# A change to a kernel

A Trainium2 kernel in Tile for eight cores. Each change is traced through the code before it is run; then its result is given, and at the end why.

## The inputs

From the reference program:

~~~python
D_MODEL = 1024
BATCH = 1
SEQ = 1024
DEPTH = 1
CHUNK = 64
EPS = 1e-6
SB_HEADS = 8
SB_HEAD_DIM = 64
SB_WIDTH = SB_HEADS * SB_HEAD_DIM
SB_BLOCK = 128
DN_HEADS = 4
DN_HEAD_DIM = 128
DN_WIDTH = DN_HEADS * DN_HEAD_DIM
CONV_WIDTH = 4
DN_CHUNK = CHUNK
ADA_SCALE = 0.3
IN_SIZES = [SB_WIDTH] * 4 + [DN_WIDTH] * 4 + [DN_HEADS] * 2 + [D_MODEL] * 2
IN_COLS = sum(IN_SIZES)
IN_SPLITS = [int(s) for s in np.cumsum(IN_SIZES)[:-1]]
kernel_name = "hybrid_stickbreak_gated_deltanet_block"
_drawn_inputs = setup_float32
def setup_float32(seed: int = 0) -> dict:
    key = jax.random.key(0)
    ks = jax.random.split(key, 16)
    f32 = jnp.float32
    D = D_MODEL
    nrm = lambda k, shape, s: jax.random.normal(k, shape, f32) * s
    dt = jnp.exp(jax.random.uniform(ks[10], (DEPTH, DN_HEADS), f32, math.log(1e-3), math.log(1e-1)))
    return {
        "x": nrm(ks[0], (BATCH, SEQ, D), 1.0),
        "c": nrm(ks[1], (BATCH, D), 1.0),
        "ada_w": nrm(ks[2], (DEPTH, D, 3 * D), ADA_SCALE * D ** -0.5),
        "ada_b": nrm(ks[3], (DEPTH, 3 * D), 0.02),
        "norm_g": 1.0 + nrm(ks[4], (DEPTH, D), 0.02),
        "w_in": nrm(ks[5], (DEPTH, D, IN_COLS), D ** -0.5),
        "sb_q_g": 1.0 + nrm(ks[6], (DEPTH, SB_HEAD_DIM), 0.02),
        "sb_k_g": 1.0 + nrm(ks[7], (DEPTH, SB_HEAD_DIM), 0.02),
        "conv_w": nrm(ks[8], (DEPTH, CONV_WIDTH, 3 * DN_WIDTH), CONV_WIDTH ** -0.5),
        "dn_a_log": jnp.log(jax.random.uniform(ks[9], (DEPTH, DN_HEADS), f32, 1.0, 16.0)),
        "dn_dt_bias": dt + jnp.log(-jnp.expm1(-dt)),
        "dn_norm_g": 1.0 + nrm(ks[11], (DEPTH, DN_HEAD_DIM), 0.02),
        "w_branch_sb": nrm(ks[12], (DEPTH, SB_WIDTH, D), SB_WIDTH ** -0.5),
        "w_branch_dn": nrm(ks[13], (DEPTH, DN_WIDTH, D), DN_WIDTH ** -0.5),
        "w_out": nrm(ks[14], (DEPTH, D, D), D ** -0.5),
    }
def setup_float32(seed=0):
    import zlib
    import numpy as np
    out = dict(_drawn_inputs(seed))
    spreads = {}
    factors = {'ada_b': 6.337,
     'norm_g': 8.0,
     'sb_q_g': 8.0,
     'sb_k_g': 8.0,
     'dn_a_log': 6.049,
     'dn_dt_bias': 2.745,
     'dn_norm_g': 8.0}
    for name, (base, spread) in spreads.items():
        noise = np.random.default_rng([zlib.crc32(name.encode()), seed]).standard_normal(out[name].shape)
        drawn = base * np.exp(spread * noise) if base else spread * noise
        out[name] = __import__('jax').numpy.asarray(drawn.astype(out[name].dtype))
    for name, factor in factors.items():
        out[name] = (out[name] * factor).astype(out[name].dtype)
    return out
def setup_inputs():
    return {k: jnp.asarray(v).astype(jnp.bfloat16) for k, v in setup_float32(0).items()}
~~~

## The kernel

This version passes the check below. Parts that the changes do not touch are left out, as marked.

~~~python
import random
import numpy as np
import ml_dtypes
import concourse.bass as bass
from concourse import mybir
from concourse.libnrt import PhysicalAddress, get_dma_mask_from_physical, logical_to_physical_core_id
F32 = mybir.dt.float32
BF = mybir.dt.bfloat16
AF = mybir.ActivationFunctionType
OP = mybir.AluOpType
AX = mybir.AxisListType
GROUPS = [list(range(8))]
P = 128
def input_shard_spec():
    ax = ("core_a", "core_b", "hbm")
# ... lines 16 to 86 stand in the diff
    masks = []
    for l in range(7):
        b = 1 << l
        same = (i[:, None] // (2 * b)) == (i[None, :] // (2 * b))
        low = ((i[:, None] // b) % 2 == 1) & ((i[None, :] // b) % 2 == 0)
        masks.append((same & low).astype(np.float32))
# ... lines 93 to 104 left out
def kernel(tc, ins, outs):
# ... lines 106 to 113 left out
    cbf_d = nc.inline_tensor(cbf, name="cbf")
    cf_d = nc.inline_tensor(cf, name="cf32")
# ... lines 116 to 129 stand in the diff
        SP = mybir.EngineType.SP
        PE = mybir.EngineType.PE
        DVE = mybir.EngineType.DVE
# ... lines 133 to 151 left out
        xt = [T([P, 1024], BF, f"xt{i}") for i in range(4)]
# ... lines 153 to 189 left out
        onesb = cb[:, P:2 * P]
# ... lines 191 to 211 left out
        hm = T([P, 8, 516], BF, "hm")
# ... lines 213 to 224 left out
        def prange(m, pst, xs, dst, base, dve=1):
            tp = pst([P, 2, 512], BF, name="tp")
            for kk_ in range(2):
                k = 2 * m + kk_
                for q in range(4):
                    nc.tensor.transpose(tp[:, kk_, q * P:(q + 1) * P], xs[q][:, k * P:(k + 1) * P], ident)
            for kk_ in range(2):
                k = 2 * m + kk_
                if kk_ == 0 or m == 3:
                    nc.vector.tensor_scalar(out=dst[:, k, base:base + 512], in0=tp[:, kk_, :], scalar1=mod[:, 1, k:k + 1],
                                            scalar2=mod[:, 0, k:k + 1], op0=OP.mult, op1=OP.add)
                else:
                    nc.scalar.activation(dst[:, k, base:base + 512], tp[:, kk_, :], AF.Identity, scale=mod[:, 1, k:k + 1], bias=mod[:, 0, k:k + 1])
        xhh = T([3, 1024], BF, "xhh")
        gqk = T([64, 1], F32, "gqk")
        gb = T([P, 1024], F32, "gb")
# ... lines 241 to 252 left out
        eg = T([P, 512], F32, "eg")
# ... lines 254 to 265 left out
        be = T([P, 4], F32, "be")
# ... lines 267 to 269 left out
        rqs = T([P, 8], F32, "rqs")
        vzf = T([P, 8, P], BF, "vzf")
# ... lines 272 to 278 stand in the diff
        ng = sm1T[:, 0:8]
        ce = T([P, 8], F32, "ce")
        nc.scalar.activation(ce[:], sm1T[:, 8:16], AF.Exp, scale=-1.0)
        nc.vector.tensor_scalar_add(ce[:], ce[:], 1.0)
        nc.vector.reciprocal(ce[:], ce[:])
# ... lines 284 to 290 stand in the diff
        mloc = T([P, 3], F32, "mloc")
        nc.vector.tensor_tensor(out=mloc[:], in0=mp[:], in1=sm1T[:, 16:19], op=OP.add)
        mall = T([P, 8, 3], F32, "mall")
        gather(mall[:], mloc[:], **AGP)
# ... lines 295 to 304 stand in the diff
        sqstat(0, 2)
        sqstat(0, 3)
        rstd(0, 4)
        for i in (0, 1, 3):
            nc.vector.tensor_scalar_mul(xt[i][:], xt[i][:], rs[:, i:i + 1])
        nc.scalar.activation(xt[2][:], xt[2][:], AF.Identity, scale=rs[:, 2:3])
        junkh = wk.tile([3, 1024], BF, name="junkh", tag="w", bufs=2)
# ... lines 312 to 315 left out
        nc.vector.tensor_copy(smT[:], smq[:, 0:15])
        dg = T([P, 12, P], BF, "dg")
        for s in (1, 0, 2):
            for j in range(4):
# ... lines 320 to 332 stand in the diff
            nc.vector.tensor_copy(zf[:, 2 * g:2 * g + 2, :], fr["zb", g][:])
        def f_ba():
            ba = zf[:, :, 128:136]
            nc.vector.tensor_copy(beta[:], ba[:, :, bass.ds(head, 1)].rearrange("p c o -> p (c o)"))
            nc.vector.tensor_copy(av[:], ba[:, :, bass.ds(head + 4, 1)].rearrange("p c o -> p (c o)"))
# ... lines 338 to 353 left out
        def f_beta():
# ... lines 355 to 361 stand in the diff
        def f_hh():
            nc.vector.tensor_tensor(out=hh[:], in0=fr["tph"][:, :, 0:3], in1=mod[:, 3, :].unsqueeze(2).broadcast_to([P, 8, 3]), op=OP.mult)
# ... lines 364 to 370 stand in the diff
            if s == 2:
                nc.scalar.copy(pT[s][:, 4:516], pps[s][:])
# ... lines 373 to 385 stand in the diff
        def act_t(s):
            sg = wk.tile([P, 512], F32, name="sgc", tag="t512", bufs=3)
            nc.scalar.activation(sg[:], pps[s][:], AF.Tanh, scale=0.5)
            sgs_[s] = sg
        def act_m(s):
            nc.vector.scalar_tensor_tensor(out=cT[s][:], in0=sgs_[s][:], scalar=1.0, in1=pps[s][:], op0=OP.add, op1=OP.mult)
        trlf = trl[:].rearrange("p c i -> p (c i)")
        def f_trl():
# ... lines 394 to 411 stand in the diff
            nc.vector.tensor_scalar_add(rk[:], fr["kqn"][:], 4e-6)
# ... lines 413 to 419 stand in the diff
            fr["sgz"] = wk.tile([P, 4, P], F32, name="sgz", tag="t512", bufs=3)
            nc.scalar.activation(fr["sgz"][:], zf[:, :, 0:128], AF.Tanh, scale=0.5)
        M = T([P, 4, P], BF, "M")
        def f_m(c):
            nc.vector.scalar_tensor_tensor(out=M[:, c, :], in0=fr["kk"][:, c, :], scalar=bb[:, c:c + 1], in1=E[:, c, :], op0=OP.mult, op1=OP.mult)
        sbs = {}
        hv = hall[:].rearrange("p (h q) k i -> p q k h i", q=2)
        def proj_pieces(q):
# ... lines 428 to 434 stand in the diff
            def sq():
# ... lines 436 to 444 stand in the diff
                nc.scalar.copy(qS[:, q * 512:q * 512 + 512], v["qk"][64:128, :])
            def lns():
                v["rks"] = wk.tile([64, 512], F32, name="rks", tag="t512", bufs=3)
                v["rqt"] = wk.tile([P, 4], F32, name="rqt")
                nc.scalar.activation(v["rks"][:], v["kns"][:], AF.Ln, bias=eps[0:64])
                nc.scalar.activation(v["rqt"][:], v["qns"][:], AF.Ln, bias=eps[:])
# ... lines 451 to 453 left out
            def kfin():
                nc.vector.tensor_scalar_mul(rqs[:, q * 4:q * 4 + 4], v["rqt"][:], -0.125)
# ... lines 456 to 462 stand in the diff
                nc.scalar.copy(vzf[:, q * 4:q * 4 + 4, :], v["vz"][:])
            return dict(qk=qk, sq=sq, kn=kn, qcopy=qcopy, lns=lns, exps=exps, kfin=kfin, vz=vz, vcopy=vcopy)
        osb = T([P, 8, 64], BF, "osb")
        sgm = T([P, 16, P], BF, "sgm")
        st = {}
        kpb = [T([P, 1025], F32, f"kp{i}") for i in range(3)]
        for i in range(3):
# ... lines 470 to 476 stand in the diff
            st[j, "wtp"] = wtp
        def p_wc(j, a):
            e = min(a + 4, j + 1)
# ... lines 480 to 486 stand in the diff
        def p_os(j):
            nc.vector.tensor_mul(osb[:, (j % 4) * 2 + j // 4, :], st[j, "ov"][:], zS[:, j, :])
        dgt = T([P, 8, P], BF, "dgt")
# ... lines 490 to 503 stand in the diff
        wb2, wo = [None], [None, None]
# ... lines 505 to 507 left out
        def load_wo(g):
# ... lines 509 to 516 stand in the diff
            gather(hall[:].rearrange("p r k i -> p r (k i)"), hw[:].rearrange("p k i -> p (k i)"), **AGP)
            gated_loads()
        add("hw", "DVE", 0.45, lambda: nc.vector.tensor_copy(hw[:], hm[:, :, bass.ds(head * 128 + 4, 128)]), bias=99)
# ... lines 520 to 522 left out
        add("tph", "PE", 0.25, f_tph, deps=["xhh"], alloc=("W", "tph"))
        add("hh", "DVE", 0.25, f_hh, deps=["tph", "modh"], uses=["tph"])
# ... lines 525 to 562 left out
        G2 = [P, 2, P]
        idb = ident.unsqueeze(1).broadcast_to(G2)
        Tm, Um, Ys, tl = [None, None], [None, None], [None, None], {}
# ... lines 566 to 571 left out
            add(f"B0{g}", "DVE", 0.2, lambda g=g: b_0(g), deps=[f"M{2 * g}", f"M{2 * g + 1}"])
# ... lines 573 to 579 stand in the diff
            Um[g] = wk.tile(G2, BF, name="Um", tag=f"Um{g}")
            nc.vector.tensor_tensor(out=Um[g][:], in0=idb, in1=tl["b0", g][:], op=OP.subtract)
        def t_0(g):
            Tm[g] = wk.tile(G2, BF, name="Tm", tag=f"Tm{g}")
            nc.vector.tensor_tensor(out=Tm[g][:], in0=idb, in1=B[0][:, 2 * g:2 * g + 2, :], op=OP.subtract)
        def y_c(l, g):
            Ys[g] = wk.tile(G2, BF, name="Y", tag=f"Y{g}")
# ... lines 587 to 595 left out
        for g in range(2):
# ... lines 597 to 599 left out
            for l in range(1, 7):
# ... lines 601 to 606 left out
                if l < 6:
                    add(f"tm{l}{g}", "PE", 2 * U1, lambda l=l, g=g: mm2(("t", l, g), lambda c: Ys[g][:, c, :], lambda c: Tm[g][:, c, :]),
                        deps=[f"Y{l}{g}", f"T{l - 1}{g}", f"um{l}{g}"], alloc=("A", f"t{l}{g}"))
                    add(f"T{l}{g}", "DVE", 0.34, lambda l=l, g=g: t_a(l, g), deps=[f"tm{l}{g}"], uses=[f"t{l}{g}"])
                    last.append(f"tm{l}{g}")
                add(f"U{l}{g}", "DVE", 0.34, lambda l=l, g=g: u_a(l, g), deps=[f"um{l}{g}"], uses=[f"u{l}{g}"])
        kv = T([P, 4, 2, P], BF, "kv", tag="xt3")
# ... lines 614 to 620 stand in the diff
            return lambda c: t_[:, c * P:(c + 1) * P]
# ... lines 622 to 624 left out
        add("be", "DVE", 0.08, lambda: nc.vector.scalar_tensor_tensor(out=be[:], in0=ec[:, 0, :], scalar=-1.0, in1=bb[:], op0=OP.mult, op1=OP.mult), deps=["ec", "bb"])
        add("zs2", "DVE", 0.6, lambda: nc.vector.scalar_tensor_tensor(out=zs[:], in0=fr["sgz"][:], scalar=1.0, in1=zf[:, :, 0:128], op0=OP.add, op1=OP.mult), deps=["sgz"], uses=["sgz"])
# ... lines 627 to 631 left out
        add("ktm", "PE", 4 * U1, lambda: tr4("ktp", c4(kT)), deps=["m1"], alloc=("A", "ktp"))
        add("kv0", "DVE", 0.6, lambda: nc.vector.tensor_tensor(out=kv[:, :, 0, :], in0=tl["ktp"][:], in1=bc(be[:]), op=OP.mult), deps=["ktm", "be"], uses=["ktp"])
        add("Kt", "DVE", 0.6, lambda: nc.vector.tensor_tensor(out=Kt[:], in0=tl["ktp"][:], in1=bc(ec[:, 1, :]), op=OP.mult), deps=["ktm", "ec"], uses=["ktp"])
        add("vtm", "PE", 4 * U1, lambda: tr4("vtp", c4(vT)), deps=["m2"], alloc=("A", "vtp"))
        add("kv1", "DVE", 0.6, lambda: nc.vector.tensor_tensor(out=kv[:, :, 1, :], in0=tl["vtp"][:], in1=bc(br[:]), op=OP.mult), deps=["vtm", "br"], uses=["vtp"])
        add("etm", "PE", 4 * U1, lambda: tr4("etp", lambda c: Em[:, c, :]), deps=["Em"], alloc=("A", "etp"))
        def f_ets():
            tl["ETs"] = T([P, 512], BF, "ETs", tag="B0")
# ... lines 640 to 659 stand in the diff
        add("rq0", "DVE", 0.08, lambda: nc.vector.tensor_scalar_add(rq[:], tl["qn"][:], 4e-6), deps=["qnm"], uses=["qn"])
        add("rq1", "POOL", 1.0, lambda: nc.gpsimd.tensor_tensor(out=rq[:], in0=rq[:], in1=mhalf[:, 0:4], op=OP.pow), deps=["rq0"])
# ... lines 662 to 668 left out
        WU = T([P, 4, 2, P], BF, "WU", tag="xt2")
# ... lines 670 to 680 stand in the diff
                nc.tensor.matmul(tl["ba", g][:, 0, c, :], WU[:, h_, 0, :], Kt[:, h_, :], start=True, stop=False)
                nc.tensor.matmul(tl["ba", g][:, 0, c, :], ident, dgl[:, h_, :], start=False, stop=True)
        S = [None] * 5
        def f_s1():
            S[1] = T([P, P], BF, "S1")
            nc.scalar.copy(S[1][:], tl["ba", 0][:, 1, 0, :])
        dgl = T([P, 4, P], BF, "dgl")
        add("dgl", "POOL", 1.1, lambda: nc.gpsimd.tensor_tensor(out=dgl[:], in0=ident.unsqueeze(1).broadcast_to([P, 4, P]), in1=bc(ec[:, 2, :]), op=OP.mult), deps=["ec"])
        def f_at(g):
            if g == 0:
                nc.vector.tensor_copy(AT[:, 0:2, :], tl["ba", 0][:, 0])
# ... lines 692 to 697 left out
        for g in range(2):
            add(f"wpm{g}", "PE", 4 * U1, lambda g=g: f_wp(g), deps=[f"U6{g}", "kv0", "kv1"], alloc=("A", f"wp{g}"))
            if g == 0:
                add("WU0", "ACT", 0.5, lambda: nc.scalar.copy(WU[:, 0:2], tl["wp", 0][:]), deps=["wpm0"], uses=["wp0"])
            else:
                add("WU1", "DVE", 0.6, lambda: nc.vector.tensor_copy(WU[:, 2:4], tl["wp", 1][:]), deps=["wpm1"], uses=["wp1"])
            add(f"bam{g}", "PE", 6 * U1, lambda g=g: f_ba(g), deps=[f"WU{g}", "Kt", "dgl"], alloc=("A", f"ba{g}"))
        add("S1", "ACT", 0.25, f_s1, deps=["bam0"], uses=["ba0"])
        for g in range(2):
            add(f"AT{g}", "ACT" if g else "DVE", 0.33, lambda g=g: f_at(g), deps=[f"bam{g}"], uses=[f"ba{g}"])
        add("Bc0", "ACT", 0.4, lambda: f_bc(0), deps=["bam0", "egm", "gps", "S1"], uses=["ba0"])
# ... lines 709 to 715 stand in the diff
            nc.vector.tensor_tensor(out=S[c + 1][:], in0=tl["s", c][:], in1=tl["Bc"][:, c, :], op=OP.add)
        for c in range(1, 4):
            add(f"sm{c}", "PE", U1, lambda c=c: f_sp(("s", c), AT[:, c, :], S[c][:]), deps=[f"AT{c // 2}", f"S{c}"], alloc=("A", f"s{c}"))
# ... lines 719 to 725 stand in the diff
        add("Qh", "DVE", 0.62, lambda: nc.vector.tensor_tensor(out=Qh[:].rearrange("p c i -> p (c i)"), in0=qe[:], in1=tl["qp"][:].rearrange("p c i -> p (c i)"), op=OP.add),
            deps=["qpm", "qe"], uses=["qp"])
# ... lines 728 to 733 left out
        def f_dn(c):
# ... lines 735 to 741 stand in the diff
            osq = wk.tile([P, P], F32, name="osq")
# ... lines 743 to 745 left out
        for c in range(4):
            if c < 3:
                add(f"dm{c}", "PE", U1, lambda c=c: f_sp(("d", c), AT[:, c, :], D[c][:]), deps=[f"D{c}", f"AT{c // 2}"], alloc=("A", f"d{c}"))
# ... lines 749 to 755 left out
        add("fo1", "POOL", 1.0, lambda: nc.gpsimd.tensor_tensor(out=fo[:], in0=fo[:], in1=mhalf[:, 0:4], op=OP.pow), deps=["fo0"])
# ... lines 757 to 762 left out
        ydT = T([P, 8, P], BF, "ydT", tag="xt1")
# ... lines 764 to 774 stand in the diff
        add("dtm", "PE", 8 * U1, f_dt, deps=["rdn"], alloc=("A", "dtp"))
        add("dT", "DVE", 0.45, lambda: nc.vector.tensor_scalar_mul(dT[:], tl["dtp"][:], smT[:, 14:15]), deps=["dtm"], uses=["dtp"])
        for ct in range(8):
            g, c = ct // 4, ct % 4
            add(f"yd{ct}", "PE", 4 * U1, lambda ct=ct: d_y(ct), deps=["dT"] + ([f"yd{ct - 1}"] if ct else []), uses=[f"ydp{g}"] if c else [], alloc=None if c else ("A", f"ydp{g}"))
            if c == 3:
                add(f"ydT{g}", "DVE", 0.62, lambda g=g: nc.vector.tensor_tensor(out=ydT[:, 4 * g:4 * g + 4, :], in0=tl["yd", g][:], in1=sgm[:, 8 + 4 * g:12 + 4 * g, :], op=OP.mult),
                    deps=[f"yd{ct}", f"sgm{2 + g}"], uses=[f"ydp{g}"])
        for q in range(2):
            p_ = proj_pieces(q)
            for k in range(4):
# ... lines 786 to 792 stand in the diff
            add(f"lns{q}", "ACT", 0.7, p_["lns"], deps=[f"kn{q}", "Tln"], uses=[f"kns{q}", f"qns{q}"], alloc=("t512", f"rks{q}"))
            add(f"exps{q}", "ACT", 0.65, p_["exps"], deps=[f"lns{q}"], uses=[f"rks{q}"])
            add(f"kf{q}", "DVE", 0.75, p_["kfin"], deps=[f"exps{q}", "gqk"], uses=[f"qk{q}", f"rks{q}"])
            add(f"vc{q}", "ACT", 0.5, p_["vcopy"], deps=[f"vz{q}3"], uses=[f"vz{q}"])
# ... lines 797 to 804 left out
        def f_sgs():
            tl["sgs"] = wk.tile([P, 8, 64], F32, name="sgs", tag="t512", bufs=3)
            nc.scalar.activation(tl["sgs"][:], vzf[:, :, 64:128], AF.Sigmoid)
        add("sgs", "ACT", 0.5, f_sgs, deps=["Tsig", "vc0", "vc1"], alloc=("t512", "sgs"))
        add("zS", "POOL", 1.1, lambda: nc.gpsimd.tensor_tensor(out=zS[:], in0=vzf[:, :, 64:128], in1=tl["sgs"][:], op=OP.mult), deps=["sgs"], uses=["sgs"])
        kpn = [0]
        def b_z(j, a):
            n = P * (j + 1)
            m = min(512, n - a)
# ... lines 814 to 820 stand in the diff
            n = P * (j + 1)
            m = min(512, n - a)
            nc.scalar.activation(st[j][:, 1024 - n + a:1024 - n + a + m], st[j, a][:, 0:m], AF.Sigmoid, scale=rqs[:, j:j + 1])
        def b_scan(j, hi, lo):
            kp = st[j]
            o = 1024 - P * (j + 1)
            nc.vector.tensor_tensor_scan(out=kp[:, o + lo:o + hi][:, ::-1], data0=kp[:, o + lo:o + hi][:, ::-1], data1=sbmask[:, o + lo:o + hi][:, ::-1],
                                         initial=kp[:, o + hi:o + hi + 1], op0=OP.mult, op1=OP.max)
        def b_w(j):
            n = P * (j + 1)
            kp, o = st[j], 1024 - n
            st[j, "w"] = wk.tile([P, 1024], BF, name="w", tag="w")
            nc.gpsimd.tensor_tensor(out=st[j, "w"][:, 0:n], in0=kp[:, o + 1:1025], in1=kp[:, o:1024], op=OP.subtract)
        for j in range(7, -1, -1):
# ... lines 835 to 843 left out
            for hi in range(n, 0, -256):
                lo = max(0, hi - 256)
# ... lines 846 to 849 left out
            add(f"wt{j}", "PE", (j + 1) * U1 * 1.3, lambda j=j: p_wt(j), deps=[f"w{j}"], uses=[f"wk{j}"], alloc=("W", f"wtp{j}"), alloc2=("wT", f"wTk{j}"))
            ws = []
            for a in range(0, j + 1, 4):
                ws.append(f"wc{j}{a}")
                add(ws[-1], "ACT", 0.1 + min(4, j + 1 - a) * 0.09, lambda j=j, a=a: p_wc(j, a), deps=[f"wt{j}"], uses=[f"wtp{j}", f"wTk{j}"])
            add(f"ov{j}", "PE", (j + 1) * U1, lambda j=j: p_ov(j), deps=ws + ["vc0", "vc1"], uses=[f"wTk{j}"], alloc=("A", f"ov{j}"))
            add(f"os{j}", "DVE", 0.16, lambda j=j: p_os(j), deps=[f"ov{j}", "zS"], uses=[f"ov{j}"])
# ... lines 857 to 875 stand in the diff
        add("sT", "ACT", 0.45, lambda: nc.scalar.copy(sT[:], tl["stp"][:]), deps=["stm"], uses=["stp"])
        for ct in range(8):
            g, c = ct // 4, ct % 4
            add(f"ys{ct}", "PE", 4 * U1, lambda ct=ct: s_y(ct), deps=["sT"] + ([f"ys{ct - 1}"] if ct else []), uses=[f"ysp{g}"] if c else [], alloc=None if c else ("A", f"ysp{g}"))
            if c == 3:
                add(f"ysT{g}", "DVE", 0.62, lambda g=g: nc.vector.tensor_tensor(out=ysT[:, 4 * g:4 * g + 4, :], in0=tl["ys", g][:], in1=sgm[:, 4 * g:4 * g + 4, :], op=OP.mult),
                    deps=[f"ys{ct}", f"sgm{g}"], uses=[f"ysp{g}"])
                add(f"yT{g}", "DVE", 0.35, lambda g=g: nc.vector.tensor_tensor(out=ysT[:, 4 * g:4 * g + 4, :], in0=ysT[:, 4 * g:4 * g + 4, :], in1=ydT[:, 4 * g:4 * g + 4, :], op=OP.add),
                    deps=[f"ysT{g}", f"ydT{g}"])
# ... lines 885 to 891 stand in the diff
            tl["tmp", n] = wk.tile([P, 256], F32, name="tmp", tag="t512", bufs=3)
            nc.vector.tensor_tensor(out=tl["tmp", n][:], in0=tl["fp", n][:], in1=gb[:, 256 * n:256 * n + 256], op=OP.mult)
        for n in range(4):
            for k in (0, 4):
                add(f"fp{n}{k}", "PE", 8 * U1, lambda n=n, k=k: f_fp(n, k), deps=["wo1", f"yT{k // 4}"] + ([f"fp{n}0"] if k else []), uses=[f"fpp{n}"] if k else [],
                    alloc=None if k else ("A", f"fpp{n}"))
            add(f"tmp{n}", "DVE", 0.37, lambda n=n: f_tmp(n), deps=[f"fp{n}4", f"gb{n // 2}"], uses=[f"fpp{n}"], alloc=("t512", f"tmpk{n}"))
# ... lines 899 to 906 stand in the diff
        def physical(logical, node):
# ... lines 908 to 923 left out
~~~

## The check

Each version is built for the chip and then run in the instruction-level simulator with its race detector on. The run must end, and the outputs must be finite and agree with the reference within bounds. A version can fail by a data race, a semaphore race, a deadlock, NaN or inf, wrong values, a read of memory that it has not written, or a refusal by the build. The simulator fills memory that was never written with NaN and refuses most reads of bytes that still belong to an earlier tile. Tile gives a tile its slot at its first write; tiles of one tag take their slots in the order in which the code first writes them, while other ready work may be reordered; a deadlock over slots is found when the kernel is built.

## Change 1, to the kernel above

~~~diff
--- before.py
+++ after.py
@@ -16,71 +16,104 @@
     return {"ada_w": (None, None, ax), "ada_b": (None, ax)}
 class _Plan:
     LAT = 0.25
-    def __init__(self, bufs, start, seed=200842, noise=4.0, hold=8.0):
+    def __init__(self, bufs, start, seeds=(), hold=4.0):
         self.bufs, self.start, self.t, self.used = bufs, start, {}, {}
-        self.rng, self.noise, self.hold = random.Random(seed), noise, hold
-    def add(self, name, eng, dur, fn, deps=(), uses=(), alloc=None, alloc2=None, ready=0.0, bias=0.0):
+        self.seeds, self.hold = seeds, hold
+    def add(self, name, eng, dur, fn, deps=(), uses=(), alloc=None, alloc2=None, ready=0.0, bias=0.0, spare=0):
         assert name not in self.t, name
         alloc = [a for a in (alloc, alloc2) if a]
         uses = tuple(uses) + tuple(a[1] for a in alloc)
-        self.t[name] = dict(n=name, e=eng, d=dur, f=fn, deps=tuple(deps), al=alloc, r=ready, b=bias)
+        ps = [k for tag, k in alloc if tag in "AZWC"]
+        sl = [(tag, k) for tag, k in alloc if tag not in "AZWC"]
+        self.t[name] = dict(n=name, e=eng, d=dur, f=fn, deps=tuple(deps), ps=ps, sl=sl, u=uses, r=ready, b=bias, sp=spare)
         for u in uses:
             self.used.setdefault(u, []).append(name)
-    def run(self, held):
-        T_, succ, indeg = self.t, {n: [] for n in self.t}, {}
+    def prepare(self):
+        T_ = self.t
+        self.succ = {n: [] for n in T_}
         for n, t in T_.items():
             for d in t["deps"]:
-                succ[d].append(n)
+                self.succ[d].append(n)
         prio = {}
         def pr(n):
             if n not in prio:
-                prio[n] = T_[n]["d"] + max([pr(m) + (self.LAT if T_[m]["e"] != T_[n]["e"] else 0) for m in succ[n]], default=0.0)
+                prio[n] = T_[n]["d"] + max([pr(m) + (self.LAT if T_[m]["e"] != T_[n]["e"] else 0) for m in self.succ[n]], default=0.0)
             return prio[n]
-        for n in T_:
+        psum = {k for t in T_.values() for k in t["ps"]}
+        for n, t in T_.items():
             pr(n)
-        psum = {k for t in T_.values() for tag, k in t["al"] if tag in "AZWC"}
-        for n in T_:
-            if any(n in self.used[k] for k in psum) and T_[n]["e"] != "PE":
-                prio[n] += self.hold
-            prio[n] += self.noise * self.rng.random()
-        order = {k: list(v) for k, v in held.items()}
-        free, end, out = {}, {}, []
-        left = dict(T_)
-        def est(t):
-            at = max(t["r"], free.get(t["e"], self.start.get(t["e"], 0.0)))
-            for d in t["deps"]:
-                if d not in end:
-                    return None
-                at = max(at, end[d] + (self.LAT if T_[d]["e"] != t["e"] else 0))
-            for tag, _ in t["al"]:
-                L = order.setdefault(tag, [])
-                nb = self.bufs[tag]
-                if len(L) >= nb:
-                    us = self.used.get(L[-nb], ())
-                    if any(u not in end for u in us):
-                        return None
-                    at = max([at] + [end[u] + self.LAT for u in us])
-            return at
-        while left:
-            best = {}
-            for n, t in left.items():
-                a = est(t)
-                if a is not None:
-                    best.setdefault(t["e"], []).append((a, n))
-            assert best, sorted(left)
-            e_, c = min(best.items(), key=lambda kv: min(kv[1])[0])
-            lo = min(c)[0]
-            a, n = max(((a, n) for a, n in c if a <= lo + 0.12), key=lambda an: prio[an[1]] + T_[an[1]]["b"])
-            t = left.pop(n)
-            for tag, key in t["al"]:
-                order[tag].append(key)
-            end[n] = a + t["d"]
-            free[t["e"]] = end[n]
+        for n, t in T_.items():
+            prio[n] += t["b"] + (self.hold if t["e"] != "PE" and any(u in psum for u in t["u"]) else 0.0)
+        self.base = prio
+    def order(self):
+        T_, LAT, bufs = self.t, self.LAT, self.bufs
+        prio = dict(self.base)
+        names = list(T_)
+        for sd in self.seeds:
+            rng = random.Random(sd)
+            for _ in range(rng.choice((1, 2, 4, 12, 40, 300))):
+                prio[rng.choice(names)] += rng.gauss(0.0, 4.0)
+        todo = {n: len(t["deps"]) for n, t in T_.items()}
+        dep_t = {n: t["r"] for n, t in T_.items()}
+        users = {u: len(v) for u, v in self.used.items()}
+        u_end = {u: 0.0 for u in self.used}
+        bank = [0.0] * 8
+        where, order, out, end = {}, {}, [], {}
+        free = dict(self.start)
+        ready = [n for n in T_ if not todo[n]]
+        while ready:
+            bt = sorted((f, b) for b, f in enumerate(bank) if f is not None)
+            best, cand = None, []
+            for n in ready:
+                t = T_[n]
+                at = max(dep_t[n], free.get(t["e"], 0.0))
+                k = len(t["ps"])
+                if k:
+                    k += t["sp"]
+                    if len(bt) < k:
+                        continue
+                    at = max(at, bt[k - 1][0])
+                ok = True
+                for tag, _ in t["sl"]:
+                    L = order.get(tag, ())
+                    if len(L) >= bufs[tag]:
+                        u = L[-bufs[tag]]
+                        if users[u]:
+                            ok = False
+                            break
+                        at = max(at, u_end[u] + LAT)
+                if ok:
+                    cand.append((at, n))
+                    if best is None or at < best[0]:
+                        best = (at, t["e"])
+            if best is None:
+                return None
+            a, n = max(((a, n) for a, n in cand if a <= best[0] + 0.12 and T_[n]["e"] == best[1]), key=lambda an: prio[an[1]])
+            t = T_[n]
+            t["banks"] = []
+            for key in t["ps"]:
+                f = max(f for f in bt if f[0] <= a)
+                bt.remove(f)
+                bank[f[1]] = None
+                where[key] = f[1]
+                t["banks"].append(f[1])
+            for tag, key in t["sl"]:
+                order.setdefault(tag, []).append(key)
+            e = end[n] = free[t["e"]] = a + t["d"]
+            for u in t["u"]:
+                users[u] -= 1
+                u_end[u] = max(u_end[u], e)
+                if not users[u] and u in where:
+                    bank[where[u]] = u_end[u] + LAT
+            ready.remove(n)
+            for m in self.succ[n]:
+                todo[m] -= 1
+                dep_t[m] = max(dep_t[m], e + (LAT if T_[m]["e"] != t["e"] else 0.0))
+                if not todo[m]:
+                    ready.append(m)
             out.append((a, n))
         self.end = end
-        for a, n in out:
-            T_[n]["f"]()
-        return out
+        return out if len(out) == len(T_) else None
 def _consts():
     i = np.arange(P)
     ident = (i[:, None] == i[None, :]).astype(np.float32)
@@ -116,14 +149,10 @@
     NB = cbf.shape[1]
     with tc.sbuf_pool(name="sb", bufs=1) as sb, tc.sbuf_pool(name="wk", bufs=2) as wk, \
             tc.psum_pool(name="ps", bufs=1) as psp:
-        def psA(shape, dt=F32, name="ps"):
-            return psp.tile(shape, dt, tag="bankA", bufs=4, name=name)
-        def psZ(shape, dt=F32, name="ps"):
-            return psp.tile(shape, dt, tag="bankZ", bufs=2, name=name)
-        def psW(shape, dt=F32, name="ps"):
-            return psp.tile(shape, dt, tag="bankW", bufs=1, name=name)
-        def psC(shape, dt=F32, name="ps"):
-            return psp.tile(shape, dt, tag="bankC", bufs=1, name=name)
+        banks, psn = [], [0]
+        def ps(shape, dt=F32, name="ps"):
+            psn[0] += 1
+            return psp.tile(shape, dt, tag=f"ps{psn[0]}", name=name, offset=2048 * (banks.pop(0) if banks else psn[0] % 8))
         def T(shape, dt, name, tag=None):
             return sb.tile(shape, dt, name=name, tag=tag or name)
         ACT = mybir.EngineType.Activation
@@ -272,7 +301,7 @@
         def bc(a):
             return a.unsqueeze(2).broadcast_to([P, 4, P])
         nc.scalar.preload_act_table_set("natural_log_exp_and_others")
-        smp = psA([P, 20], BF)
+        smp = ps([P, 20], BF)
         nc.tensor.transpose(smp[:, 0:19], sm1[:], ident[0:19, 0:19])
         sm1T = T([P, 19], F32, "sm1T")
         nc.vector.tensor_copy(sm1T[:], smp[:, 0:19])
@@ -284,7 +313,7 @@
         scb = T([P, 8], BF, "scb")
         nc.vector.tensor_mul(scb[:], ce[:], sm1T[:, 8:16])
         sqstat(1, 1)
-        mp = psA([P, 3])
+        mp = ps([P, 3])
         for j in range(3):
             for k in range(8):
                 nc.tensor.matmul(mp[:, j:j + 1], ada[:, k, j * P:(j + 1) * P], scb[:, k:k + 1], start=(k == 0), stop=(k == 7))
@@ -295,10 +324,10 @@
         mcol = mall[:].rearrange("p r f -> p (r f)")
         nc.vector.tensor_copy(wzb[0:1, 0, 0:1], mloc[0:1, 0:1])
         late_loads()
-        warm = psA([P, 384], name="warm")
+        warm = ps([P, 384], name="warm")
         for k in range(12):
             nc.tensor.matmul(warm[:], ident, ada[:, k % 8, :], start=True, stop=True)
-        smq = psC([P, 16], BF)
+        smq = ps([P, 16], BF)
         nc.tensor.transpose(smq[:, 0:15], sm[:], ident[0:15, 0:15])
         smT = T([P, 15], F32, "smT")
         sqstat(0, 0)
@@ -320,13 +349,13 @@
                 n = 3 * j + s
                 nc.gpsimd.tensor_scalar(out=dg[:, n, :], in0=ident, scalar1=smT[:, n:n + 1], scalar2=0.0, op0=OP.mult, op1=OP.add)
         for m in range(4):
-            prange(m, psA, xt[0:4], hm, 4)
+            prange(m, ps, xt[0:4], hm, 4)
         nc.gpsimd.tensor_copy(adf[:], adt[:])
         pps, sgs_, fr = {}, {}, {}
         def f_zb(c):
             g = c // 2
             if c % 2 == 0:
-                fr["zb", g] = psZ([P, 2, 136], name="zb")
+                fr["zb", g] = ps([P, 2, 136], name="zb")
             for k in range(8):
                 nc.tensor.matmul(fr["zb", g][:, c % 2, :], hm[:, k, 4 + P * c:4 + P * (c + 1)], wzb[:, k, :], start=(k == 0), stop=(k == 7))
         def f_zf(g):
@@ -355,7 +384,7 @@
             nc.vector.tensor_scalar_add(beta[:], beta[:], 1.0)
             nc.vector.reciprocal(beta[:], beta[:])
         def f_tph():
-            fr["tph"] = psW([P, 8, 4], BF)
+            fr["tph"] = ps([P, 8, 4], BF)
             for k in range(8):
                 nc.tensor.transpose(fr["tph"][:, k, 0:3], xhh[:, k * P:(k + 1) * P], ident[0:3, 0:3])
         hh = T([P, 8, 3], F32, "hh")
@@ -364,7 +393,7 @@
             nc.vector.tensor_tensor(out=hm[:, :, 1:4], in0=hh[:], in1=mod[:, 2, :].unsqueeze(2).broadcast_to([P, 8, 3]), op=OP.add)
         def proj(s, k0):
             if k0 == 0:
-                pps[s] = psA([P, 512])
+                pps[s] = ps([P, 512])
             for k in range(k0, k0 + 4):
                 nc.tensor.matmul(pps[s][:], wdn[:, k, s, :], hm[:, k, 4:516], start=(k == 0), stop=(k == 7))
         def pcopy(s):
@@ -373,13 +402,13 @@
             else:
                 nc.vector.tensor_copy(pT[s][:, 4:516], pps[s][:])
         def halo_mm(s):
-            fr["halo", s] = psC([P, 4])
+            fr["halo", s] = ps([P, 4])
             for k in range(8):
                 nc.tensor.matmul(fr["halo", s][:, 0:3], wdn[:, k, s, :], hm[:, k, 1:4], start=(k == 0), stop=(k == 7))
         def hcopy(s):
             nc.vector.tensor_copy(pT[s][:, 1:4], fr["halo", s][:, 0:3])
         def conv(s):
-            cp = psA([P, 512])
+            cp = ps([P, 512])
             for j in range(4):
                 nc.tensor.matmul(cp[:], dg[:, 3 * j + s, :], pT[s][:, 1 + j:513 + j], start=(j == 0), stop=(j == 3))
             pps[s] = cp
@@ -394,18 +423,18 @@
             for c in range(4):
                 nc.vector.tensor_scalar_mul(trl[:, c, :], trif, ld[:, c:c + 1])
         def f_gps():
-            fr["gps"] = psA([P, 4, P], name="gps")
+            fr["gps"] = ps([P, 4, P], name="gps")
             for c in range(4):
                 nc.tensor.matmul(fr["gps"][:, c, :], trl[:, c, :], strf, start=True, stop=True)
         def f_sqk():
             fr["sqk"] = wk.tile([P, 512], BF, name="sqk", tag="b512", bufs=3)
             nc.vector.tensor_tensor(out=fr["sqk"][:], in0=kT[:], in1=kT[:], op=OP.mult)
         def f_kqn():
-            fr["kqn"] = psW([P, 4], name="kqn")
+            fr["kqn"] = ps([P, 4], name="kqn")
             for c in range(4):
                 nc.tensor.matmul(fr["kqn"][:, c:c + 1], fr["sqk"][:, c * P:(c + 1) * P], onesb[:, 0:1], start=True, stop=True)
         def f_kk():
-            fr["kk"] = psA([P, 4, P], name="kk")
+            fr["kk"] = ps([P, 4, P], name="kk")
             for c in range(4):
                 nc.tensor.matmul(fr["kk"][:, c, :], kT[:, c * P:(c + 1) * P], kT[:, c * P:(c + 1) * P], start=True, stop=True)
         def f_bb():
@@ -413,7 +442,7 @@
             nc.vector.reciprocal(bb[:], rk[:])
             nc.vector.tensor_mul(bb[:], bb[:], beta[:])
         def f_gcol():
-            fr["gcol"] = psC([P, 3, 4], name="gcol")
+            fr["gcol"] = ps([P, 3, 4], name="gcol")
             for n, m_ in enumerate((trif, strf, onef)):
                 nc.tensor.matmul(fr["gcol"][:, n, :], m_, ld[:], start=True, stop=True)
         def f_sgz():
@@ -428,7 +457,7 @@
             v = {}
             def qk(k0):
                 if k0 == 0:
-                    v["qk3"] = psZ([P, 4, P], name="qk")
+                    v["qk3"] = ps([P, 4, P], name="qk")
                     v["qk"] = v["qk3"][:].rearrange("p h i -> p (h i)")
                 for k in range(k0, k0 + 2):
                     nc.tensor.matmul(v["qk3"][:], wsb[:, k, 0:2, :].rearrange("p a c -> p (a c)"), hv[:, q, k], start=(k == 0), stop=(k == 7))
@@ -436,9 +465,9 @@
                 v["sqs"] = wk.tile([P, 512], BF, name="sqs", tag="b512", bufs=3)
                 nc.scalar.activation(v["sqs"][:], v["qk"], AF.Square)
             def kn():
-                v["kns"] = psA([64, 512], name="kns")
+                v["kns"] = ps([64, 512], name="kns")
                 nc.tensor.matmul(v["kns"][:], selk, v["sqs"][:], start=True, stop=True)
-                v["qns"] = psW([P, 4], name="qns")
+                v["qns"] = ps([P, 4], name="qns")
                 for c in range(4):
                     nc.tensor.matmul(v["qns"][:, c:c + 1], v["sqs"][:, c * P:(c + 1) * P], selq, start=True, stop=True)
             def qcopy():
@@ -456,7 +485,7 @@
                 nc.vector.scalar_tensor_tensor(out=kS[:, q * 512:q * 512 + 512], in0=v["qk"][0:64, :], scalar=gqk[:], in1=v["rks"][:], op0=OP.mult, op1=OP.mult)
             def vz(c):
                 if c == 0:
-                    v["vz"] = psC([P, 4, P], name="vz")
+                    v["vz"] = ps([P, 4, P], name="vz")
                 for k in range(8):
                     nc.tensor.matmul(v["vz"][:, c, :], hall[:, 2 * c + q, k, :], wsb[:, k, 2:4, :].rearrange("p a c -> p (a c)"), start=(k == 0), stop=(k == 7))
             def vcopy():
@@ -470,7 +499,7 @@
             nc.gpsimd.memset(kpb[i][:, 1024:1025], 1.0)
         def p_wt(j):
             w = st[j, "w"]
-            wtp = psW([P, 8, P], BF, name="wtp")
+            wtp = ps([P, 8, P], BF, name="wtp")
             for b in range(j + 1):
                 nc.tensor.transpose(wtp[:, b, :], w[:, b * P:(b + 1) * P], ident)
             st[j, "wT"] = wk.tile([P, 8, P], BF, name="wT")
@@ -480,7 +509,7 @@
             nc.scalar.copy(st[j, "wT"][:, a:e, :], st[j, "wtp"][:, a:e, :])
         def p_ov(j):
             wT = st[j, "wT"]
-            ov = psA([P, 64], name="ov")
+            ov = ps([P, 64], name="ov")
             for b in range(j + 1):
                 nc.tensor.matmul(ov[:], wT[:, b, :], vzf[:, b, 0:64], start=(b == 0), stop=(b == j))
             st[j, "ov"] = ov
@@ -490,14 +519,14 @@
         nc.gpsimd.tensor_tensor(out=dgt[:], in0=ident.unsqueeze(1).broadcast_to([P, 8, P]), in1=mcol[:, 16:24].unsqueeze(2).broadcast_to([P, 8, P]), op=OP.mult)
         def p_gbm(n):
             dgf = dgt[:].rearrange("p k i -> p (k i)")
-            sbs["gb"] = psC([P, 512], name="gbp")
-            nc.tensor.matmul(sbs["gb"][:], onesb, dgf[:, 512 * n:512 * n + 512], start=True, stop=True)
+            sbs["gb", n] = ps([P, 512], name="gbp")
+            nc.tensor.matmul(sbs["gb", n][:], onesb, dgf[:, 512 * n:512 * n + 512], start=True, stop=True)
         def p_gbc(n):
-            nc.scalar.copy(gb[:, 512 * n:512 * n + 512], sbs["gb"][:])
+            nc.scalar.copy(gb[:, 512 * n:512 * n + 512], sbs["gb", n][:])
         def p_mg(g, c):
             if c == 0:
-                sbs["mg"] = psC([P, 4, P], name="mg")
-            mg = sbs["mg"]
+                sbs["mg", g] = ps([P, 4, P], name="mg")
+            mg = sbs["mg", g]
             for k in range(8):
                 nc.tensor.matmul(mg[:, c, :], wm[g][:, k, c * P:(c + 1) * P], hw[:, k, :], start=(k == 0), stop=(k == 7))
         wbs = T([P, 4, 1024], BF, "wbs")
@@ -509,8 +538,8 @@
             wo[g] = T([P, 4, 1024], BF, f"wo{g}", tag="hall" if g else "hm")
             nc.sync.dma_start(out=wo[g][:], in_=ins["w_out"][0][512 * g:512 * g + 512].rearrange("(a p) n -> p a n", p=P))
         U1 = 0.066
-        pl = _Plan({"A": 4, "Z": 2, "W": 1, "C": 1, "kp": 3, "w": 2, "wT": 2, "t512": 3, "b512": 3},
-                   {"PE": 16.2, "DVE": 16.6, "ACT": 16.2, "POOL": 17.0}, seed=200842, noise=4.0, hold=8.0)
+        pl = _Plan({"kp": 3, "w": 2, "wT": 2, "t512": 3, "b512": 3},
+                   {"PE": 16.2, "DVE": 16.6, "ACT": 16.2, "POOL": 17.0}, seeds=(786205, 753833, 549323, 879306, 187781, 680984, 677967, 656040, 196443, 616909, 146592, 862331, 57206, 638827, 897221, 194334, 609167, 782736, 186005, 98336, 463905, 588271, 970069, 293704, 184125, 643365, 2100, 919742, 872863, 407060, 793896, 262578, 139801, 970334, 948898, 398313, 786592, 243904, 464364, 736886, 701279, 462230, 345289, 814881, 104399))
         add = pl.add
         held = {}
         def f_hall():
@@ -573,7 +602,7 @@
         for l in range(1, 7):
             add(f"B{l}", "POOL", 1.1, lambda l=l: b_l(l), deps=[f"B{l - 1}"] if l > 1 else [f"M{c}" for c in range(4)])
         def mm2(key, lhs, rhs):
-            tl[key] = psA(G2, name="inv")
+            tl[key] = ps(G2, name="inv")
             for c in range(2):
                 nc.tensor.matmul(tl[key][:, c, :], lhs(c), rhs(c), start=True, stop=True)
         def u_0(g):
@@ -614,7 +643,7 @@
         Kt = T([P, 4, P], BF, "Kt")
         inT = T([P, 4, P], BF, "inT")
         def tr4(key, src):
-            tl[key] = psA([P, 4, P], BF, name=key)
+            tl[key] = ps([P, 4, P], BF, name=key)
             for c in range(4):
                 nc.tensor.transpose(tl[key][:, c, :], src(c), ident)
         def c4(t_):
@@ -640,20 +669,20 @@
             nc.scalar.copy(tl["ETs"][:].rearrange("p (c i) -> p c i", i=P), tl["etp"][:])
         add("ETs", "ACT", 0.5, f_ets, deps=["etm", "b0m0", "b0m1", "T00", "T01", "B1"], uses=["etp"])
         def f_kq():
-            tl["kq"] = psA([P, 4, P], name="kq")
+            tl["kq"] = ps([P, 4, P], name="kq")
             for c in range(4):
                 nc.tensor.matmul(tl["kq"][:, c, :], kT[:, c * P:(c + 1) * P], qT[:, c * P:(c + 1) * P], start=True, stop=True)
         add("kqm", "PE", 4 * U1, f_kq, deps=["m0", "m1"], alloc=("A", "kq"))
         add("inT", "DVE", 0.62, lambda: nc.vector.tensor_tensor(out=inT[:], in0=tl["kq"][:], in1=tl["ETs"][:].rearrange("p (c i) -> p c i", i=P), op=OP.mult),
             deps=["kqm", "ETs"], uses=["kq"])
         def f_eg():
-            tl["eg"] = psA([P, 512], name="egp")
+            tl["eg"] = ps([P, 512], name="egp")
             nc.tensor.matmul(tl["eg"][:], onef, trlf, start=True, stop=True)
         add("egm", "PE", 0.95, f_eg, deps=["trl"], alloc=("A", "egp"))
         add("eg", "ACT", 0.53, lambda: nc.scalar.activation(eg[:], tl["eg"][:], AF.Exp), deps=["egm", "Tln"], uses=["egp"])
         add("qe", "POOL", 1.1, lambda: nc.gpsimd.tensor_tensor(out=qe[:], in0=qT[:], in1=eg[:], op=OP.mult), deps=["eg", "m0"])
         def f_qn():
-            tl["qn"] = psA([P, 4], name="qn_")
+            tl["qn"] = ps([P, 4], name="qn_")
             for c in range(4):
                 nc.tensor.matmul(tl["qn"][:, c:c + 1], tl["sqq"][:, c * P:(c + 1) * P], onesb[:, 0:1], start=True, stop=True)
         add("qnm", "PE", 0.15, f_qn, deps=["sqq"], uses=["sqq"], alloc=("A", "qn"))
@@ -670,11 +699,11 @@
         AT = T([P, 4, P], BF, "AT")
         Qh = T([P, 4, P], BF, "Qh")
         def f_wp(g):
-            tl["wp", g] = psA([P, 2, 2, P], name="wp")
+            tl["wp", g] = ps([P, 2, 2, P], name="wp")
             for c in range(2):
                 nc.tensor.matmul(tl["wp", g][:, c], Um[g][:, c, :], kv[:, 2 * g + c], start=True, stop=True)
         def f_ba(g):
-            tl["ba", g] = psA([P, 2, 2, P], name="bap")
+            tl["ba", g] = ps([P, 2, 2, P], name="bap")
             for c in range(2):
                 h_ = 2 * g + c
                 nc.tensor.matmul(tl["ba", g][:, 1, c, :], Kt[:, h_, :], WU[:, h_, 1, :], start=True, stop=True)
@@ -709,7 +738,7 @@
         add("Bc1", "ACT", 0.4, lambda: f_bc(1), deps=["bam1", "Bc0"], uses=["ba1"])
         sall = T([P, 8, P], BF, "sall")
         def f_sp(key, a, b):
-            tl[key] = psA([P, P], name="sp")
+            tl[key] = ps([P, P], name="sp")
             nc.tensor.matmul(tl[key][:], a, b, start=True, stop=True)
         def f_sn(c):
             S[c + 1] = T([P, P], BF, f"S{c + 1}")
@@ -719,7 +748,7 @@
             add(f"S{c + 1}", "DVE", 0.2, lambda c=c: f_sn(c), deps=[f"sm{c}", f"Bc{c // 2}"], uses=[f"s{c}"])
         add("sall", "CC", 2.2, lambda: gather(sall[:], S[4][:], **AGP), deps=["S4"])
         def f_qp():
-            tl["qp"] = psA([P, 4, P], name="qp")
+            tl["qp"] = ps([P, 4, P], name="qp")
             for c in range(4):
                 nc.tensor.matmul(tl["qp"][:, c, :], WU[:, c, 0, :], inT[:, c, :], start=True, stop=True)
         add("qpm", "PE", 4 * U1, f_qp, deps=["WU0", "WU1", "inT"], alloc=("A", "qp"))
@@ -735,7 +764,7 @@
             nc.vector.tensor_tensor(out=D[c + 1][:], in0=tl["d", c][:], in1=tl["Bc"][:, c, :], op=OP.add)
         def f_oc(c):
             if c == 0:
-                tl["op"] = psC([P, 4, P], name="op_")
+                tl["op"] = ps([P, 4, P], name="op_")
             nc.tensor.matmul(tl["op"][:, c, :], inT[:, c, :], WU[:, c, 1, :], start=True, stop=False)
             nc.tensor.matmul(tl["op"][:, c, :], Qh[:, c, :], D[c][:], start=False, stop=True)
         def f_osq(c):
@@ -764,11 +793,11 @@
         def d_y(ct):
             g, c = ct // 4, ct % 4
             if c == 0:
-                tl["yd", g] = psA([P, 4, P], name="ydp")
+                tl["yd", g] = ps([P, 4, P], name="ydp")
             for h in range(4):
                 nc.tensor.matmul(tl["yd", g][:, c, :], wb2[0][:, h, ct * P:(ct + 1) * P], dT[:, h, :], start=(h == 0), stop=(h == 3))
         def f_dt():
-            tl["dtp"] = psA([P, 4, P], name="dtp")
+            tl["dtp"] = ps([P, 4, P], name="dtp")
             for h in range(4):
                 for q in range(2):
                     nc.tensor.matmul(tl["dtp"][:, h, :], rdn[:, (2 * h + q) * P:(2 * h + q + 1) * P], ident, start=(q == 0), stop=(q == 1))
@@ -786,7 +815,7 @@
                 add(f"qk{q}{k}", "PE", 8 * U1, lambda p_=p_, k=k: p_["qk"](2 * k), deps=["hall"] + ([f"qk{q}{k - 1}"] if k else []), uses=[f"qk{q}"] if k else [],
                     alloc=None if k else ("Z", f"qk{q}"))
                 add(f"vz{q}{k}", "PE", 8 * U1, lambda p_=p_, k=k: p_["vz"](k), deps=["hall"] + ([f"vz{q}{k - 1}"] if k else []), uses=[f"vz{q}"] if k else [],
-                    alloc=None if k else ("C", f"vz{q}"))
+                    alloc=None if k else ("C", f"vz{q}"), spare=2)
             add(f"sq{q}", "ACT", 0.55, p_["sq"], deps=[f"qk{q}3"], uses=[f"qk{q}"], alloc=("b512", f"sqs{q}"))
             add(f"kn{q}", "PE", 0.45, p_["kn"], deps=[f"sq{q}"], uses=[f"sqs{q}"], alloc=("A", f"kns{q}"), alloc2=("W", f"qns{q}"))
             add(f"qc{q}", "ACT", 0.5, p_["qcopy"], deps=[f"qk{q}3"], uses=[f"qk{q}"])
@@ -814,7 +843,7 @@
             if a == 0:
                 st[j] = kpb[kpn[0] % 3]
                 kpn[0] += 1
-            z = psZ([P, 512], name="z")
+            z = ps([P, 512], name="z")
             st[j, a] = z
             nc.tensor.matmul(z[:, 0:m], qS[:, j * P:(j + 1) * P], kS[:, a:a + m], start=True, stop=True)
         def b_sg(j, a):
@@ -857,19 +886,19 @@
         rsb = T([P, 512], BF, "rsb")
         add("rsb", "CC", 2.0, lambda: gather(rsb[:], osb[:].rearrange("p a b -> p (a b)"), **A2A), deps=[f"os{j}" for j in range(8)])
         for g in range(2):
-            add(f"gbm{g}", "PE", 4 * U1, lambda g=g: p_gbm(g), alloc=("C", f"gbp{g}"))
+            add(f"gbm{g}", "PE", 4 * U1, lambda g=g: p_gbm(g), alloc=("C", f"gbp{g}"), spare=2)
             add(f"gb{g}", "ACT", 0.5, lambda g=g: p_gbc(g), deps=[f"gbm{g}"], uses=[f"gbp{g}"])
         for i, g in enumerate((2, 3, 0, 1)):
             for c in range(4):
                 add(f"mg{g}{c}", "PE", 8 * U1, lambda g=g, c=c: p_mg(g, c), deps=[f"mg{g}{c - 1}"] if c else [], uses=[f"mgp{g}"] if c else [],
-                    alloc=None if c else ("C", f"mgp{g}"), ready=37.5 + 3.3 * i)
-            add(f"sgm{g}", "ACT", 0.5, lambda g=g: nc.scalar.activation(sgm[:, 4 * g:4 * g + 4, :], sbs["mg"][:], AF.Sigmoid), deps=[f"mg{g}3", "Tsig"], uses=[f"mgp{g}"])
+                    alloc=None if c else ("C", f"mgp{g}"), spare=2, ready=37.5 + 3.3 * i)
+            add(f"sgm{g}", "ACT", 0.5, lambda g=g: nc.scalar.activation(sgm[:, 4 * g:4 * g + 4, :], sbs["mg", g][:], AF.Sigmoid), deps=[f"mg{g}3", "Tsig"], uses=[f"mgp{g}"])
         sT = T([P, 4, P], BF, "sT")
         ysT = T([P, 8, P], BF, "ysT", tag="xt0")
         def s_y(ct):
             g, c = ct // 4, ct % 4
             if c == 0:
-                tl["ys", g] = psA([P, 4, P], name="ysp")
+                tl["ys", g] = ps([P, 4, P], name="ysp")
             for a in range(4):
                 nc.tensor.matmul(tl["ys", g][:, c, :], wbs[:, a, ct * P:(ct + 1) * P], sT[:, a, :], start=(a == 0), stop=(a == 3))
         add("stm", "PE", 4 * U1, lambda: tr4("stp", lambda a: rsb[:, P * a:P * a + P]), deps=["rsb"], alloc=("A", "stp"))
@@ -885,7 +914,7 @@
         fin = [T([P, 256], BF, f"fin{n}") for n in range(4)]
         def f_fp(n, k0):
             if k0 == 0:
-                tl["fp", n] = psA([P, 256], name="fp")
+                tl["fp", n] = ps([P, 256], name="fp")
             for k in range(k0, k0 + 4):
                 nc.tensor.matmul(tl["fp", n][:], ysT[:, k, :], wo[k // 4][:, k % 4, 256 * n:256 * n + 256], start=(k == 0), stop=(k == 7))
         def f_tmp(n):
@@ -899,8 +928,13 @@
             add(f"fin{n}", "DVE", 0.33, lambda n=n: nc.vector.tensor_tensor(out=fin[n][:], in0=tl["tmp", n][:], in1=x8[:, 256 * n:256 * n + 256], op=OP.add),
                 deps=[f"tmp{n}"], uses=[f"tmpk{n}"])
             add(f"st{n}", "OUT", 1.6, lambda: None, deps=[f"fin{n}"] + ([f"st{n - 1}"] if n else []))
-        for a, n in pl.run(held):
-            print("PLAN %.1f %s %s" % (a, pl.t[n]["e"], n))
+        def emit(t):
+            banks[:] = t["banks"]
+            t["f"]()
+            assert not banks, t["n"]
+        pl.prepare()
+        for a, n in pl.order():
+            emit(pl.t[n])
         region.__exit__(None, None, None)
         ov_ = out[0].rearrange("(q h p) d -> p q h d", p=P, q=2)
         every = [T([P, 8, 256], BF, f"every{n}", tag=f"wm{n}") for n in range(4)]
~~~

### Trace

1. Hunks in order.
- `_Plan`: constructor takes `seeds`, `hold=4.0`; `add` gains `spare` and splits allocs into `ps` (tags A, Z, W, C) and `sl` (kp, w, wT, t512, b512). `run` becomes `prepare` and `order`, with eight bank times.
- PSUM helpers `psA/psZ/psW/psC` (4+2+1+1 banks) become one `ps`, with tag `ps{n}` and `offset=2048*bank`.
- Setup tiles (`smp`, `mp`, `warm`, `smq`, `prange`) and all planned tiles move to `ps`.
- `sbs["gb"]` becomes `sbs["gb", n]`, and `sbs["mg"]` becomes `sbs["mg", g]`.
- Constructor call: PSUM tags leave `bufs`; 45 seeds are given.
- `vz`, `gbm`, `mg` get `spare=2`.
- The emission loop sets `banks[:] = t["banks"]`, calls the function and asserts that `banks` is empty. `held` is no longer passed.

2. Setup banks. `banks` is empty, so `psn[0] % 8` decides: `smp` 1, `mp` 2, `warm` 3, `smq` 4, the four `prange` tiles 5, 6, 7, 0. All eight differ, so no setup tile shares a bank with another. Their readers (`tensor_copy(smT...)`, the `prange` evacuations) are written before the planned emission. `warm` is never read; its twelve matmuls precede everything planned.

3. Are the sizes legal at one bank each? `tp` [128,2,512] bf16 is 2048 bytes; `wtp` [128,8,128] bf16 is 2048; `[P,4,P]` and `[P,2,2,P]` fp32 are 2048; `[P,512]` fp32 is 2048; `zb` [128,2,136] fp32 is 1088. Offsets run 0 to 14336, and 14336 + 2048 = 16384, the 16 KiB per partition that the Trainium skill's PSUM page states. No tile crosses a bank.

4. First trip of `order`. `bank = [0.0]*8`, and `bt` is sorted by (time, bank). The first one-bank item has k = 1 and `bt[0][0]` = 0.0. `f = max(f for f in bt if f[0] <= a)` takes (0.0, 7); it is removed, `bank[7] = None`. Bank 7 last held `prange` m=2. Its evacuation is already written in the code, so the new tile follows old readers. The next alloc takes bank 6.

5. A two-bank item: `kn` has `alloc=("A", kns)` and `alloc2=("W", qns)`, so k = 2 and `at >= bt[1][0]`; at least two entries satisfy `f[0] <= a`. `t["banks"]` has two numbers. The function calls `ps` for `kns`, then `qns`, popping in that order, and the assert sees an empty list. `wt{j}` has W in `ps` and wT in `sl`: one bank, one `ps` call.

6. A spare item: `vz00` has k = 1 + 2 = 3, so three banks must be free, and only one is taken. `vz01` has `alloc=None`, `ps` empty, k = 0, and `if k:` skips the spare as well, so an already open group is never blocked by its own spare. The same holds for `mg{g}1..3`.

7. Could a bank be handed over while a reader of the old tile is still to be emitted? `bank[where[u]]` leaves None only when `users[u]` reaches 0, and `users` counts every item in `self.used[u]`, the allocator included. For `qk0`: `qk00..03`, `sq0`, `qc0`, `kf0` all list it. For `ba0`: `bam0`, `S1`, `AT0`, `Bc0`. For `kns0/qns0`: `kn0`, `lns0`. For `mgp2`: `mg20..23`, `sgm2`. For `fpp3`: `fp30`, `fp34`, `tmp3`. The printed functions read no other planned PSUM tile under these keys. So on these paths each new tile is written, in code order, after the last reader of the old one. The adds for early projections, `M`, `um` and `z` stand in omitted lines.

8. Does each planned call pop exactly its banks? `tr4`, `f_kq`, `f_eg`, `f_qn`, `f_wp`, `f_ba`, `mm2`, `f_sp`, `f_qp`, `f_dt`: one `ps` each, and the shown adds carry one A alloc each. `d_y`, `s_y`, `f_fp`, `p_mg` and `vz` call it only on the first piece, exactly where `alloc` is non-None. `f_tph`: W, one call. A bank left over would trip the assert.

9. Renamed dictionary entries. `p_gbm(n)` writes `sbs["gb", n]`; `p_gbc(n)` reads it, with `deps=[f"gbm{g}"]` and n = g. `p_mg(g, 0)` writes `sbs["mg", g]`; c = 1..3 depend on c-1; `sgm{g}` reads the same key after `mg{g}3`, with g bound in the lambda. This is needed now: with C gone as a single-bank tag, two groups may be open together, and the old shared name would have mixed them up.

10. SBUF tags under the changed order. `sl` items check `L[-bufs[tag]]`: for the fourth `t512` key, the first key's users must all be placed, else `ok = False`. `kp` has 3 slots, matching `kpb[kpn[0] % 3]`, advanced at emission in plan order. `Ys[g]` is one name per g: `tm{l}` depends on `um{l}`, and `T{l}` on `tm{l}`. Whether `Y{l+1}` follows `T{l}` stands in omitted lines. `ETs` in tag `B0` keeps its dependencies on the B0 readers, so a new priority order cannot put it before them.

11. Can `order` return None? That makes `for a, n in pl.order()` fail at build. It needs every ready item short of banks or slots. A large wait-for set exists (two `qk`, two `vz`, `kk`, `gps`), but the spare of 2 keeps long groups from filling the last banks. The seeds and `random.Random` are fixed, so the outcome is fixed; it cannot be computed by hand over 45 perturbations.

12. Bank sharing at run time. Tiles of different tags now meet at one offset. Does a later tile race with an earlier one? Tile generates releases that depend on all accessors, and its bank-level dependencies serialise engines; a tile at an occupied bank must wait. Could a later tile take a bank before an earlier one and close a cycle? All first writers of these tiles are PE instructions, and the plan puts the earlier tile's users before the later one in code order. A cycle would need the later tile to jump ahead while its consumers wait on the earlier one. Nothing printed forces that, but how overlapping offsets are ordered is not shown.

13. Accumulation flags. Each tile owns its bank while live, so `start=True` clearing the 2 KiB zero region reaches only that tile's columns. `f_ba` closes its `[:,1]` group before opening `[:,0]`, inside one bank, as the column groups run one after another.

14. Weighing. No printed line gives a certain fault. The riskiest access is a planned tile's first PE write into a bank reused under another tag. It is closed in code order by `if not users[u] and u in where`, which frees the bank only after its last user is placed. The remaining risks are a deadlock over fixed banks, and a build refusal of the offsets or an empty plan. The forecast is a pass.

Verdict before the run: it passes the check (chance of passing: 74 in 100).

### Result

The version passed the check.

## Why change 1 passed

A near version deadlocked:

~~~text
concourse.bass_interp.DeadlockException: Deadlock detected!
Tile wtp_1346 (needed by I-1347, InstMatmult from kernel.py::504) is waiting for a slot of tag 'ps117' of pool 'ps' (bufs=1); live tiles on the bytes of that tag's free slots: mg_1080.
If tiles on the same bytes must be live at the same time, give one of them other bytes, for example with offset= or a larger ring window.
Core 0, ins I-1349, InstMatmult from kernel.py::531 deadlocked waiting for instruction I-1347, InstMatmult from kernel.py::504 to start in instruction I-1349
Core 0, ins I-1350, InstMatmult from kernel.py::531 deadlocked waiting for instruction I-1349, InstMatmult from kernel.py::531 to start in instruction I-1350
[cut]
~~~

From that version to this one:

~~~diff
--- before.py
+++ after.py
@@ -520,12 +520,12 @@
         def p_gbm(n):
             dgf = dgt[:].rearrange("p k i -> p (k i)")
-            sbs["gb"] = ps([P, 512], name="gbp")
-            nc.tensor.matmul(sbs["gb"][:], onesb, dgf[:, 512 * n:512 * n + 512], start=True, stop=True)
+            sbs["gb", n] = ps([P, 512], name="gbp")
+            nc.tensor.matmul(sbs["gb", n][:], onesb, dgf[:, 512 * n:512 * n + 512], start=True, stop=True)
         def p_gbc(n):
-            nc.scalar.copy(gb[:, 512 * n:512 * n + 512], sbs["gb"][:])
+            nc.scalar.copy(gb[:, 512 * n:512 * n + 512], sbs["gb", n][:])
         def p_mg(g, c):
             if c == 0:
-                sbs["mg"] = ps([P, 4, P], name="mg")
-            mg = sbs["mg"]
+                sbs["mg", g] = ps([P, 4, P], name="mg")
+            mg = sbs["mg", g]
             for k in range(8):
                 nc.tensor.matmul(mg[:, c, :], wm[g][:, k, c * P:(c + 1) * P], hw[:, k, :], start=(k == 0), stop=(k == 7))
@@ -893,5 +893,5 @@
                 add(f"mg{g}{c}", "PE", 8 * U1, lambda g=g, c=c: p_mg(g, c), deps=[f"mg{g}{c - 1}"] if c else [], uses=[f"mgp{g}"] if c else [],
                     alloc=None if c else ("C", f"mgp{g}"), spare=2, ready=37.5 + 3.3 * i)
-            add(f"sgm{g}", "ACT", 0.5, lambda g=g: nc.scalar.activation(sgm[:, 4 * g:4 * g + 4, :], sbs["mg"][:], AF.Sigmoid), deps=[f"mg{g}3", "Tsig"], uses=[f"mgp{g}"])
+            add(f"sgm{g}", "ACT", 0.5, lambda g=g: nc.scalar.activation(sgm[:, 4 * g:4 * g + 4, :], sbs["mg", g][:], AF.Sigmoid), deps=[f"mg{g}3", "Tsig"], uses=[f"mgp{g}"])
         sT = T([P, 4, P], BF, "sT")
         ysT = T([P, 8, P], BF, "ysT", tag="xt0")
~~~

The easiest place to break was the merging of the old `bankC` into eight shared banks. Before the change, `psC` had `bufs=1` and the plan's "C" tag allowed one live key, so one group's reader came before the next group's first write, and a single name `sbs["mg"]` was enough. Now two `mg` groups may be open together in two banks.

`sbs["mg", g] = ps([P, 4, P], name="mg")` and the `sgm{g}` read of `sbs["mg", g][:]` keep each group on its own tile. In the near version, `p_mg` for a second group rebinds `sbs["mg"]` while the first is open. The first group's later pieces and its `sgm` then use the other tile, so real accesses no longer match the users counted under `mgp{g}`. The plan frees a bank at the last counted user, yet the tile still has accesses emitted later.

The message fits: `wtp_1346` waits for the bytes of `ps117`, and `live tiles on the bytes of that tag's free slots: mg_1080`. Later PE instructions wait behind I-1347, first among them I-1349, the `p_mg` matmul of line 531. The live tile is an `mg` tile, and only `p_mg` and `sgm{g}` use the name `sbs["mg"]`, so the overlap is between `mg` groups; which two is not printed. `gb` has the same defect, but the message does not name it. The deciding rule, that a tile cannot start on bytes of a live tile, comes from the message.

On a chip. No chip run of this version is shown, and a pass in the simulator leaves that open.

The trace in hindsight. The forecast was right. Step 9 decided it: with the C tag gone, "two groups may be open together, and the old shared name would have mixed them up". It foresaw mixing, not the deadlock that the near run shows; steps 7 and 12 carry the other half, a bank freed at its last counted user and a live tile making a successor wait. Two sentences of the trace go too far. Step 11 says that the spare of 2 keeps long groups from filling the last banks, but only `vz`, `gbm` and `mg` carry it; `qk`, which step 11 itself lists, has four pieces and no spare. Step 12 says that a cycle would need the later tile to jump ahead while its consumers wait on the earlier one; in the near run the later tile's first write only had to stand in the PE order before matmuls still to be run on the earlier tile.

The pass settles the doubts of steps 11 and 12 for this build: `order` returned a plan, and the offsets closed no cycle. Steps 7 and 10 left some adds to omitted lines, and step 11 could not compute the plan. Step 12 admitted that the ordering of overlapping offsets is not shown; the message now shows that the later tile waits.

To carry over. When single-buffer PSUM tags are merged into a shared set of banks placed by a plan, check that each group that may now overlap another keeps its tile under its own key, so that the tile's real accesses match the users after which the plan reuses its bank.
